# A change to a kernel

A Trainium2 kernel in raw Bass. Each change is traced through the code before it is run; then its result is given, and at the end why.

## The inputs

From the reference program:

~~~python
D_MODEL = 1024
BATCH = 1
SEQ = 128
DEPTH = 2
DEC_BATCH = 1
DEC_SEQ = 512
PAST_LEN = 128
GRID_W = 64
EPS = 1e-6
HG_HEADS = 8
HG_DK = 64
HG_DV = 64
HG_CHUNK = 32
FORGET_FLOOR = 1e-6
MLA_HEADS = 8
MLA_Q_LORA = 384
MLA_KV_LORA = 256
MLA_NOPE = 64
MLA_ROPE = 32
MLA_V = 64
MLA_SCALE = (MLA_NOPE + MLA_ROPE) ** -0.5
ROPE_AXIS_DIM = MLA_ROPE // 2
ROPE_BASE = 10000.0
Q_BLOCK = 128
MIX_WIDTH = HG_HEADS * HG_DV + MLA_HEADS * MLA_V
IN_WIDTHS = (HG_HEADS * HG_DK, HG_HEADS * HG_DK, HG_HEADS * HG_DK, HG_HEADS * HG_DV, HG_HEADS * HG_DV, MLA_Q_LORA, MLA_KV_LORA, MLA_ROPE)
IN_WIDTH = 3 * HG_HEADS * HG_DK + 2 * HG_HEADS * HG_DV + MLA_Q_LORA + MLA_KV_LORA + MLA_ROPE
PEER_HEADS = 8
PEER_NKEYS = 128
PEER_EXPERTS = PEER_NKEYS * PEER_NKEYS
PEER_DQ = 256
PEER_TOPK = 16
TOK_BLOCK = 128
kernel_name = 'hymba_hgrn2_mla_peer_diffusion_step'
~~~

The reference program's inputs, by name, type and shape:

~~~text
x_prompt: float32 [1, 128, 1024]
x_sample: float32 [1, 512, 1024]
cache_ckv: float32 [1, 2, 128, 256]
cache_kpe: float32 [1, 2, 128, 32]
state_hgrn: float32 [1, 2, 2, 8, 64, 64]
c: float32 [1, 1024]
c_ctx: float32 [1024]
w_ada: float32 [2, 1024, 6144]
b_ada: float32 [2, 6144]
norm_mix: float32 [2, 1024]
w_in: float32 [2, 1024, 3232]
hgrn_lb_logits: float32 [2, 2, 512]
hgrn_norm: float32 [2, 64]
mla_q_norm: float32 [2, 384]
mla_wqb: float32 [2, 384, 768]
mla_kv_norm: float32 [2, 256]
mla_wkvb: float32 [2, 256, 1024]
w_out: float32 [2, 1024, 1024]
norm_ffn: float32 [2, 1024]
peer_wq: float32 [2, 1024, 2048]
peer_keys: float32 [2, 2, 8, 128, 128]
peer_u: float32 [2, 16384, 1024]
peer_v: float32 [2, 16384, 1024]
final_norm: float32 [1024]
~~~

## The kernel

This version passes the check below. Parts that the changes do not touch are left out, as marked.

~~~python
from contextlib import ExitStack
import numpy as np
import concourse.bass as bass
from concourse import mybir
ALU = mybir.AluOpType
ACT = mybir.ActivationFunctionType
AX = mybir.AxisListType
F32 = mybir.dt.float32
I32 = mybir.dt.int32
U32 = mybir.dt.uint32
U8 = mybir.dt.uint8
P = 128
D = 1024
KC = D // P
DEPTH = 2
EPS = 1e-6
FLOOR = 1e-6
SEQ, DEC, PAST = 128, 512, 128
TILES = (SEQ // P, DEC // P)
PASSES = [(g, l) for l in range(DEPTH) for g in range(2)]
NT = [TILES[g] for g, _ in PASSES]
U0 = [sum(NT[:p]) for p in range(4)]
NU = sum(NT)
H, DK = 8, 64
# ... lines 25 to 30 left out
WR = 3
GR = 10
CU = 2
CV = 2
WG = 16
NG = P // WG
WCH = 2
# ... lines 38 to 54 stand in the diff
    def add(name, us, *args, need=None, pace=1.0):
        out.append(((name, *args), us * pace, need))
    for i in range(N_ADA // ADA):
        add("ada", 10, 0, i)
    add("adafin", 1, 0)
    for p, (g, l) in enumerate(PASSES):
        nt, u0, big = NT[p], U0[p], 3.5 if g else 1
        for b, (t0, t1) in enumerate(BATCHES[p]):
# ... lines 63 to 69 left out
                add("adafin", 1, 1)
            if b == 0:
                add("small", 0, p)
# ... lines 73 to 82 stand in the diff
        add("latT", 3 * nt, p)
        add("kn", 10 * big, p)
        add("va", 4 * big, p)
        for t in range(nt):
# ... lines 87 to 137 left out
        step, us = (trunk[i] if w == 0 else nxt)[:2]
# ... lines 139 to 147 left out
PLAN = plan()
# ... lines 149 to 151 left out
def raises(step):
# ... lines 153 to 157 left out
    if name == "norm":
        n = 4 if a[2] else 2
        return {"ms": 1, "rt": 1, "xn": 1, "tp": n, "te": n}
# ... lines 161 to 170 stand in the diff
        p = a[0]
        n = 2 * NT[p] + PASSES[p][0]
        return {"tp": n, "te": n}
    if name in ("kn", "va"):
        n = H if name == "kn" else NT[a[0]] + PASSES[a[0]][0]
# ... lines 176 to 209 left out
    for step in PLAN + [("end",)]:
# ... lines 211 to 215 left out
PLACE = {step: k for k, step in enumerate(PLAN)}
def before(k, name):
    return TALLY[k].get(name, 0)
def after(step, name):
    return TALLY[PLACE[step] + 1].get(name, 0)
def weight_tiles():
    out = []
    for k, step in enumerate(PLAN):
        name, a = step[0], step[1:]
        it, wu = before(k, "it"), before(k, "wu")
# ... lines 226 to 237 left out
        for i, (array, index) in enumerate(srcs):
# ... lines 239 to 243 left out
    for k, step in enumerate(PLAN):
        if step[0] in ("u", "v"):
# ... lines 246 to 250 left out
WEIGHTS = weight_tiles()
GATHERS = gathers()
# ... lines 253 to 255 left out
def build(nc, A, O):
    with ExitStack() as ctx:
        def sb(name, shape, dt=F32):
            return ctx.enter_context(nc.sbuf_tensor(name, shape, dt))
# ... lines 260 to 265 left out
        hT = sb("hT", [P, KC, DEC])
        hflat = hT[:, :, :].rearrange("p a b -> p (a b)")
        cqT = hT[:, 0:3, :]
        ckvT = hflat[:, 1536:2816].rearrange("p (a b) -> p a b", a=2)
        mT = hflat[:, 3072:4096].rearrange("p (c t) -> p c t", t=P)
        wring = sb("wring", [P, WR, KC, P])
        wqb = sb("wqb", [P, 3, H * DQ])
        wkvb = sb("wkvb", [P, 2, H * P])
# ... lines 274 to 285 stand in the diff
        att = V
        GT = sb("GT", [P, 4, 512])
        qpT = GT[:, :, :].rearrange("p a b -> p (a b)").rearrange("p (a t) -> p a t", t=P)
# ... lines 289 to 296 left out
        Pn = lat[:, 0:1280].rearrange("p (b k) -> p b k", b=2)
        PT = lat[:, 1280:2560].rearrange("p (b a t) -> p b a t", b=2, t=P)
# ... lines 299 to 313 stand in the diff
        nrm = sb("nrm", [P, DEPTH, 2, KC])
        mods = sb("mods", [P, DEPTH, N_ADA, 2])
# ... lines 316 to 350 left out
        pp = ps("pp", [P, 2, 1024])
# ... lines 352 to 356 left out
        s_sw = sem("s_sw")
        s_wb = sem("s_wb")
        s_keys = sem("s_keys")
        s_Sst = sem("s_Sst")
# ... lines 361 to 365 left out
        C = {name: sem("s_" + name) for name in (
# ... lines 367 to 369 left out
            "tp",
            "te",
            "td",
            "wu",
            "mods",
# ... lines 375 to 384 stand in the diff
            "mx",
            "pv",
# ... lines 387 to 398 left out
            "rb",
            "y",
# ... lines 401 to 411 stand in the diff
            for dst, src in consts:
                sp.dma_start(dst, src).then_inc(s_const, 16)
            n = 0
            for k, step in enumerate(PLAN):
                name, a = step[0], step[1:]
                while n < len(WEIGHTS) and WEIGHTS[n][3] == k:
                    array, index, _, _ = WEIGHTS[n]
                    if n >= WR:
                        which, value = WEIGHTS[n - WR][2]
                        sp.wait_ge(C[which], value)
                    src = A[array]
                    for i in index:
                        src = src[i]
                    dst = wring[:, n % WR, :, 0:src.shape[2]] if src.shape[2] < P else wring[:, n % WR]
                    sp.dma_start(dst, src).then_inc(s_w[n % WR], 16)
                    n += 1
                if name == "small":
                    p, = a
                    g, l = PASSES[p]
                    if p:
                        sp.wait_ge(C["it"], after(("score", p - 1, NT[p - 1] - 1), "it"))
                        sp.wait_ge(C["tk"], U0[p])
                        sp.wait_ge(C["tp"], after(("soft", U0[p] - 1), "tp"))
                    sp.dma_start(qrow[:, :], A["qrow"][l]).then_inc(s_sw, 16)
                    sp.dma_start(kvrow[:, :], A["kvrow"][l]).then_inc(s_sw, 16)
# ... lines 437 to 454 stand in the diff
                elif name == "va":
                    p = a[0]
                    sp.wait_ge(C["it"], before(k + 1, "it"))
                    sp.dma_start(keysT, A["keys"][PASSES[p][1]]).then_inc(s_keys, 16)
                elif name == "y":
                    i = a[0] - (NU - 5)
                    if i == 0:
                        sp.wait_ge(C["it"], after(("sc", 3, NT[3] - 1, H - 1), "it"))
                        sp.wait_ge(C["td"], before(len(PLAN), "td"))
                        sp.dma_start(frow, A["frow"]).then_inc(s_frow, 16)
                    sp.wait_ge(C["y"], i + 1)
                    sp.dma_start(O["y"][i], yt[:, i % 2, :]).then_inc(s_yst[i % 2], 16)
            sp.wait_ge(s_out, 16 * 4)
            sp.wait_ge(s_Sst, 16 * 2)
            sp.wait_ge(s_yst[0], 16 * 3)
            sp.wait_ge(s_yst[1], 16 * 2)
        @block.gpsimd
        def _(pool):
            pool.iota(iota16[:, :], [[1, TOPK]], base=0, channel_multiplier=0,
                      allow_small_or_imprecise_dtypes=True).then_inc(s_const, 16)
            for n, (u, col, table, _) in enumerate(GATHERS):
                if table == "peer_u":
                    rows = eidx[:, u % 3, col:col + 1]
                    if col % TOPK == 0:
                        pool.wait_ge(C["eh"], H * u + col // TOPK + 1)
                else:
                    rows = eidxT[:, u % 3, token(col):token(col) + 1]
                    if col == 0:
                        pool.wait_ge(C["te"], after(("soft", u), "te"))
                if n >= GR:
                    which, value = GATHERS[n - GR][3]
# ... lines 486 to 494 left out
        def _(pe):
# ... lines 496 to 504 left out
            def pair(by):
                n = len(items)
                if n >= 2:
                    pe.wait_ge(C[items[n - 2][0]], items[n - 2][1])
                freed[by] += 1
                items.append((by, freed[by]))
                return pp[:, n % 2, :]
            def transposes(pieces, signal=True):
                n = len(banks)
                if n >= 2:
                    pe.wait_ge(C[banks[n - 2][0]], banks[n - 2][1])
                freed["te"] += 1
                banks.append(("te", freed["te"]))
                for i, piece in enumerate(pieces):
                    m = piece.shape[1]
                    ins = nc.tensor.transpose(tb[0:m, n % 2, i * P:(i + 1) * P], piece, ident[:, :])
                ins.then_inc(C["tp"], 1)
                return n % 2
            def copied():
                pe.wait_ge(C["te"], freed["te"])
# ... lines 525 to 531 left out
            def norm(k, p, t, which):
                pe.wait_ge(C["xn"], before(k, "xn") + 1)
                for i in range(2):
                    transposes([xn[:, (4 * i + c) * P:(4 * i + c + 1) * P] for c in range(4)])
                if which:
                    copied()
                    for i in range(2):
                        transposes([mT[:, 4 * i + c, :] for c in range(4)])
            def project(k, p, b, j):
                t0, t1 = BATCHES[p][b]
                if j == 0:
# ... lines 543 to 597 stand in the diff
                pe.wait_ge(C["cn"], before(k, "cn"))
                pe.wait_ge(s_sw, 16 * n_small(p))
                for t in range(NT[p]):
                    transposes([cq[:, t, i * P:(i + 1) * P] for i in range(3)])
                for t in range(NT[p] + g):
                    transposes([ckv[:, t, i * P:(i + 1) * P] for i in range(2)] + [kpe[:, t, :]])
                copied()
            def keys_T(k, p):
                keys = (NT[p] + PASSES[p][0]) * P
                pe.wait_ge(s_wb, 32 * (p + 1))
                for hh in range(H):
                    b = pair("ia")
                    for k0 in range(0, keys, 512):
                        kn = min(512, keys - k0)
# ... lines 612 to 615 left out
            def values(k, p):
# ... lines 617 to 624 left out
            def queries(k, p, t):
# ... lines 626 to 637 left out
            def scores(k, p, t, hh):
# ... lines 639 to 677 left out
                project_chunk(i, "id", lambda out, w, m, c: nc.tensor.matmul(
                    out, m, w, start=(c == 0), stop=(c == KC - 1)))
# ... lines 680 to 682 left out
                project_chunk(i, "ia", lambda out, w, m, c: nc.tensor.matmul(
                    out, w, m, start=(c == 0), stop=(c == KC - 1)))
            def sub_key_scores(k, p, t):
# ... lines 686 to 693 left out
            def modulation(k, l, i):
                out = pair("id")
                for j in range(ADA):
                    wt = wtile()
# ... lines 698 to 701 left out
            def sum_v(k, u, c):
# ... lines 703 to 706 left out
                cols = [c * CV + i for i in range(CV)]
                rows = [landed(pe, "peer_v", u, col) for col in cols]
                for half in range(2):
                    for col, row in zip(cols, rows):
                        q, i = col % 4, col // 4
                        at = 32 * (col % (2 * WG)) + 31 - i
# ... lines 713 to 717 left out
            def soft(k, u):
                pe.wait_ge(C["ix"], u + 1)
                transposes([idxf])
            def gelu(k, u):
                pe.wait_ge(C["wv"], u + 1)
                transposes([gl[:, :]])
            def finish(k, u):
                p = max(q for q in range(4) if U0[q] <= u)
# ... lines 726 to 733 stand in the diff
                    do[step[0]](k, *step[1:])
        @block.scalar
        def _(act):
            def got_t(n):
                act.wait_ge(C["tp"], n + 1)
                return tb[:, n % 2, :].rearrange("p (c t) -> p c t", t=P)
            def got_pair(n):
                act.wait_ge(C["it"], n + 1)
                return pp[:, n % 2, :]
            def copy(dst, src, **kw):
                return nc.scalar.activation(dst, src, ACT.Copy, **kw)
            def root(k, dst, src):
                act.wait_ge(C["ms"], before(k, "ms") + 1)
                nc.scalar.activation(dst, src, ACT.Sqrt).then_inc(C["rt"], 1)
            def norm(k, p, t, which):
                g, l = PASSES[p]
                if which == 0 and t == 0:
                    act.wait_ge(C["mods"], l + 1)
                root(k, st[:, 2:3], st[:, 1:2])
                n = before(k, "tp")
                for i in range(2):
# ... lines 755 to 761 stand in the diff
                if which:
                    u = U0[p] + t
                    if u >= 2:
                        act.wait_ge(C["gu"], H * TOPK * (u - 1))
                    for i in range(2):
                        src = got_t(n + 2 + i)
                        copy(h2[:, u % 2, 512 * i:512 * (i + 1)].rearrange("p (c t) -> p c t", t=P), src)\
                            .then_inc(C["te"], 1)
            def project(k, p, b, j):
                g = PASSES[p][0]
                t0, t1 = BATCHES[p][b]
                nt, w = t1 - t0, (t1 - t0) * P
                src = got_pair(before(k, "it"))
                nat = src.rearrange("p (t n) -> p t n", n=P)[:, 0:nt, :]
                cols = slice(t0 * P, t1 * P)
# ... lines 777 to 782 left out
                elif j < 20:
                    ins = nc.scalar.activation(GT[:, t0:t1, (j - 16) * P:(j - 15) * P], nat, ACT.Silu)
                elif j < 23:
                    ins = copy(cq[:, t0:t1, (j - 20) * P:(j - 19) * P], nat)
                elif j < 25:
                    ins = copy(ckv[:, g + t0:g + t1, (j - 23) * P:(j - 22) * P], nat)
# ... lines 789 to 804 stand in the diff
                for t in range(NT[p] + PASSES[p][0]):
                    src = got_t(n)
                    n += 1
                    copy(ckvT[:, :, t * P:(t + 1) * P], src[:, 0:2, :])
                    copy(kT[64:96, :, t * P:(t + 1) * P],
                         src[0:ROPE, 2:3, :].to_broadcast([ROPE, H, P])).then_inc(C["te"], 1)
            def keys_T(k, p):
                keys = (NT[p] + PASSES[p][0]) * P
                for hh in range(H):
                    copy(kT[0:64, hh, 0:keys], got_pair(before(k, "it") + hh)[0:64, 0:keys]).then_inc(C["ia"], 1)
            def values(k, p):
                for t in range(NT[p] + PASSES[p][0]):
                    copy(vatt[:, t, :], got_pair(before(k, "it") + t)[:, 0:512]).then_inc(C["ia"], 1)
            def queries(k, p, t):
                b = got_pair(before(k, "it"))
                copy(qn.rearrange("p (a n) -> p a n", a=2), b.rearrange("p (a n) -> p a n", a=2)[:, :, 0:QL])\
                    .then_inc(C["ia"], 1)
                for i in range(2):
                    copy(QT[0:DQ, 4 * i:4 * i + 4, :], got_t(before(k, "tp") + i)[0:DQ, :, :]).then_inc(C["te"], 1)
            def scores(k, p, t, hh):
                keys = (NT[p] + PASSES[p][0]) * P
                b = got_pair(before(k, "it"))
                if hh == 0:
                    act.wait_ge(s_out, 32 * (PASSES[p][1] + 1))
# ... lines 829 to 834 left out
            def head(k, p, t, hh):
# ... lines 836 to 841 left out
            def output(k, p, t, step):
# ... lines 843 to 872 left out
            def place(u, group):
# ... lines 874 to 877 left out
                dst = wz[:, at:at + 32 * WG].rearrange("p (i q z) -> p i q z", q=4, z=32)[:, :, :, 0]
                src = wvT[:, :].rearrange("p (q i) -> p i q", q=4)[:, n * group:n * group + n, :]
# ... lines 880 to 896 left out
            do = {"norm": norm, "inp": project, "hg": recurrence, "hgfin": out_norm, "latn": latents, "latT": latents_T,
# ... lines 898 to 904 left out
        def _(dve):
            v = nc.vector
            linked = 0
            def link(ins):
                nonlocal linked
                linked += 1
                ins.then_inc(c_dve, 1)
                dve.wait_ge(c_dve, linked)
            def rms(k, src, junk, s, n):
                link(v.tensor_tensor_reduce(junk, src, src, 1.0, 0.0, ALU.mult, ALU.add, s[:, 0:1]))
                v.tensor_scalar(s[:, 1:2], s[:, 0:1], 1.0 / n, EPS, ALU.mult, ALU.add).then_inc(C["ms"], 1)
                dve.wait_ge(C["rt"], before(k, "rt") + 1)
                link(v.reciprocal(s[:, 3:4], s[:, 2:3]))
            def norm(k, p, t, which):
# ... lines 919 to 936 stand in the diff
                        f = sigq[:, 4 + 4 * d + a, t0 * P:t1 * P]
# ... lines 938 to 1019 stand in the diff
                link(v.tensor_reduce(st8[:, 0, :], sq, AX.X, ALU.add))
                v.tensor_scalar(st8[:, 1, :], st8[:, 0, :], 1.0 / DK, EPS, ALU.mult, ALU.add).then_inc(C["ms"], 1)
                dve.wait_ge(C["rt"], before(k, "rt") + 1)
                link(v.reciprocal(st8[:, 3, :], st8[:, 2, :]))
                link(v.tensor_tensor(ov, ov, st8[:, 3, :].unsqueeze(2).to_broadcast([P, H, DK]), ALU.mult))
                link(v.tensor_tensor(ov, ov, hrow[:, l, :].unsqueeze(1).to_broadcast([P, H, DK]), ALU.mult))
                v.tensor_tensor(o[:, t, :], o[:, t, :], GT[:, t, :], ALU.mult).then_inc(C["hg"], 1)
            def rotate(vec, n, cos, sin):
                x1, x2 = vec[:, :, 0, :], vec[:, :, 1, :]
                tmp = [rt[:, i, 0:n * 8].rearrange("p (a b) -> p a b", b=8) for i in range(4)]
# ... lines 1030 to 1035 left out
            def latents(k, p):
                g, nt = PASSES[p][0], NT[p]
                dve.wait_ge(s_sw, 16 * n_small(p))
# ... lines 1039 to 1098 left out
                v.tensor_tensor(x[:, g + t, :], x[:, g + t, :], xn[:, :], ALU.add).then_inc(C["id"], 1)
# ... lines 1100 to 1157 left out
            def gelu(k, u):
# ... lines 1159 to 1175 left out
            def result(k, u):
# ... lines 1177 to 1182 left out
                v.scalar_tensor_tensor(out, x[:, i, :], sty[:, 3:4], frow, ALU.mult, ALU.mult).then_inc(C["y"], 1)
            def modulation(k, l, i):
# ... lines 1185 to 1187 left out
                v.tensor_tensor(mods[:, l, js, :], pp[:, n % 2, 0:2 * ADA].rearrange("p (j c) -> p j c", c=2),
                                bada[:, l, js].unsqueeze(2).to_broadcast([P, ADA, 2]), ALU.add).then_inc(C["id"], 1)
            def modulation_end(k, l):
                dve.wait_ge(C["id"], before(k, "id"))
                for which in range(2):
                    a = Am[:, l, which, :, :]
                    link(v.tensor_scalar(a, mods[:, l, (3 * which + 1) * KC:(3 * which + 2) * KC, :], 1.0, None, ALU.add))
                    ins = v.tensor_tensor(a, a, nrm[:, l, which, :].unsqueeze(2).to_broadcast([P, KC, 2]), ALU.mult)
                    if which == 0:
                        link(ins)
# ... lines 1198 to 1204 stand in the diff
                ins = v.tensor_tensor(lt[:, i], lbl[:, :, i, :], top, ALU.subtract)
                if i == 0:
                    link(ins)
# ... lines 1208 to 1210 left out
            link(v.reciprocal(lt[:, 3], lt[:, 3]))
            link(v.tensor_tensor(lt[:, 0], lt[:, 0], lt[:, 3], ALU.mult))
            link(v.tensor_tensor(lt[:, 1], lt[:, 1], lt[:, 3], ALU.mult))
            link(v.tensor_tensor(lb[:, :, 0, :], lt[:, 0], lt[:, 0], ALU.subtract))
# ... lines 1215 to 1222 stand in the diff
                    do[step[0]](k, *step[1:])
def kernel(**inputs):
    import concourse.bacc as _bacc
# ... lines 1226 to 1229 left out
    def rows(a):
# ... lines 1231 to 1236 left out
    mk = masks()
# ... lines 1238 to 1268 left out
    A = {k: nc.dram_tensor(f"in_{k}", v.shape, mybir.dt.from_np(v.dtype), kind="ExternalInput").ap()
         for k, v in arrays.items()}
    O = {k: nc.dram_tensor(f"out_{k}", s, F32, kind="ExternalOutput").ap() for k, s in outs.items()}
# ... lines 1272 to 1274 left out
    state = r["out_state"].transpose(0, 2, 3, 1, 4).reshape(1, DEPTH, 2, H, DK, DK)
    return (y[None, :SEQ], y[None, SEQ:], r["out_ckv"][None], r["out_kpe"][None], state)
~~~

## The check

Each version is built for the chip and then run in the instruction-level simulator with its race detector on. The run must end, and the outputs must be finite and agree with the reference within bounds. A version can fail by a data race, a semaphore race, a deadlock, NaN or inf, wrong values, a read of memory that it has not written, or a refusal by the build. The simulator fills memory that was never written with NaN and refuses most reads of bytes that still belong to an earlier tile.

## Change 1, to the kernel above

~~~diff
--- before.py
+++ after.py
@@ -38,17 +38,16 @@
 PACE = 1.6
 NCU = H * TOPK // CU
 NCV = H * TOPK // CV
-LEVELS = (4, 8, 16, 32, 64)
+LEVELS = (1, 2, 4, 8, 16, 32, 64)
+MERGED = 5
 LV = len(LEVELS) + 2
 BATCHES = [[(0, 1)], [(0, 4)], [(0, 1)], [(0, 3), (3, 4)]]
 def masks():
     s, t = np.arange(P)[:, None], np.arange(P)[None, :]
-    out = np.zeros((2, 1 + len(LEVELS), P, P), np.int32)
-    for d in range(2):
-        a, b = (s, t) if d == 0 else (t, s)
-        out[d, 0] = (s // 4 == t // 4) & (a <= b)
-        for i, c in enumerate(LEVELS):
-            out[d, 1 + i] = (s // (2 * c) == t // (2 * c)) & (a // c % 2 == 0) & (b // c % 2 == 1)
+    out = np.zeros((2, 3, P, P), np.int32)
+    out[0, 0] = s == t
+    for i, c in enumerate(LEVELS[:MERGED]):
+        out[(i + 1) // 3, (i + 1) % 3] = (s // (2 * c) == t // (2 * c)) & (s // c % 2 != t // c % 2)
     return out
 def trunk_steps():
     out = []
@@ -73,10 +72,9 @@
             add("fgate", 4, p, b)
             for t in range(t0, t1):
                 for m in range(LV):
-                    add("hg", 7.5, p, 0, t, m)
-        for t in reversed(range(nt)):
-            for m in range(LV):
-                add("hg", 7.5, p, 1, t, m)
+                    add("hg", 4.5, p, t, m)
+        if g:
+            add("hgS", 5, p)
         for t in range(nt):
             add("hgfin", 4, p, t)
         add("latn", 3 + 3 * nt, p)
@@ -161,10 +159,16 @@
     if name == "inp":
         return {"it": 1, "ia": 1}
     if name == "hg":
-        out = {"it": 1, "id": 1, "lv": (2, *[1] * (LV - 2), 0)[a[3]]}
-        return out | ({"tp": 1, "te": 1, "o": 1, "S": 1, "hgn": 1} if a[3] == LV - 1 else {})
+        m = a[2]
+        if m == LV - 1:
+            return {"it": 1, "ia": 1, "tp": 2, "te": 2, "o": 1}
+        return {"it": 1, "id" if m <= MERGED else "ia": 1, "lv": 1, "hk": int(m == 0)}
+    if name == "hgS":
+        return {"S": 1}
+    if name == "fgate":
+        return {"fg": 1}
     if name == "hgfin":
-        return {"ms": 1, "rt": 1, "hg": 1}
+        return {"ms": 1, "rt": 1, "hg": 1} | ({"it": 1, "id": 1} if PASSES[a[0]][0] else {})
     if name == "latn":
         return {"ms": 1, "rt": 1, "cn": 1}
     if name == "latT":
@@ -274,12 +278,15 @@
         keysT = wkvb[:, :, :].rearrange("p c (s k) -> p (c s) k", k=NK)
         U = sb("U", [P, 7680])
         sigq = U[:, 0:6144].rearrange("p (a t) -> p a t", t=DEC)
-        Pt = U[:, 6144:6656].rearrange("p (g t) -> p g t", t=P)
-        Xt = U[:, 6656:7168].rearrange("p (g t) -> p g t", t=P)
+        Kt = U[:, 6144:7168].rearrange("p (d g t) -> p d g t", d=2, t=P)
         wqbf = wqb[:, :, :].rearrange("p a b -> p (a b)")
         QP = wqbf[:, 0:1024].rearrange("p (b g t) -> p b g t", b=2, t=P)
         KX = wqbf[:, 1024:2048].rearrange("p (b g t) -> p b g t", b=2, t=P)
-        Asb = wkvb[:, 0, :].rearrange("p (e g t) -> p e g t", e=2, t=P)
+        Pt = wkvb[:, 0, :].rearrange("p (d g t) -> p d g t", d=2, t=P)
+        Xt = wkvb[:, 1, :].rearrange("p (d g t) -> p d g t", d=2, t=P)
+        Asb = hflat[:, 3072:4096].rearrange("p (a t) -> p a t", t=P)
+        Uc = hflat[:, 0:2048].rearrange("p (d t n) -> p d t n", d=2, t=4)
+        hT1 = hflat[:, 2048:3072].rearrange("p (c t) -> p c t", t=P)
         kT = U[:, 0:5120].rearrange("p (h k) -> p h k", h=H)
         vatt = U[:, 5120:7680].rearrange("p (a n) -> p a n", n=512)
         V = sb("V", [P, 4, 512])
@@ -299,15 +306,16 @@
         idxf = lat[:, 2816:2944]
         xn = sb("xn", [P, D])
         rt = xn[:, 0:512].rearrange("p (i n) -> p i n", i=4)
-        KTn = xn[:, 0:512].rearrange("p (g t) -> p g t", t=P)
-        Kt = xn[:, 512:1024].rearrange("p (g t) -> p g t", t=P)
+        KTn = xn[:, :].rearrange("p (d g t) -> p d g t", d=2, t=P)
         ring = sb("ring", [P, GR, D])
         h2 = sb("h2", [P, 2, D])
         wz = sb("wz", [P, 2 * 32 * WG + 32])
         wvT = sb("wvT", [P, P])
         S = sb("S", [P, 2, 4, DK])
         ident = sb("ident", [P, P])
-        mk = sb("mk", [P, 2, 6, P], U8)
+        mk = sb("mk", [P, 6, P], U8)
+        one = sb("one", [P, 1])
+        Dt = sb("Dt", [P, 2, 4, 4])
         rope = sb("rope", [P, 2, 4, 16])
         cond = sb("cond", [P, KC, 2])
         bada = sb("bada", [P, DEPTH, N_ADA])
@@ -375,10 +383,11 @@
             "ms",
             "rt",
             "xn",
+            "fg",
+            "hk",
             "lv",
             "o",
             "S",
-            "hgn",
             "hg",
             "cn",
             "qr",
@@ -401,11 +410,19 @@
         )}
         consts = [(ident[:, :], A["ident"]), (cond[:, :, :], A["cond"]), (bada[:, :, :], A["b_ada"]),
                   (nrm[:, :, :, :], A["nrm"]), (lbl[:, :, :, :], A["lbl"]), (x[:, :, :], A["x"]),
-                  (U[:, 0:2 * 6 * P].bitcast(I32).rearrange("p (d m t) -> p d m t", d=2, t=P), A["masks"]),
+                  (U[:, 0:6 * P].bitcast(I32).rearrange("p (d m t) -> p d m t", d=2, t=P), A["masks"]),
                   (rope[:, :, :, :], A["rope"]), (hrow[:, :, :], A["hrow"])]
         CONST = 16 * len(consts)
         def n_small(p):
             return sum(2 + 3 * PASSES[i][0] for i in range(p + 1))
+        def both(a, b):
+            return bass.AP(a.tensor, a.offset, [a.ap[0], [b.offset - a.offset, 2], *a.ap[1:]])
+        def halves(arr, d, c):
+            return arr[:, d].rearrange("p g (n two c) -> p (g n) two c", two=2, c=c)
+        def state_in(t, d, nt):
+            first = t == 0 if d == 0 else t == nt - 1
+            src = S[:, d].rearrange("p g n -> p (g n)") if first else Uc[:, d, t - 1 if d == 0 else t + 1]
+            return src.rearrange("p (g n) -> p g n", n=DK)
         block = ctx.enter_context(nc.Block())
         @block.sync
         def _(sp):
@@ -437,18 +454,17 @@
                     if g:
                         sp.dma_start(ckv[:, 0, :], A["cache_ckv"][l]).then_inc(s_sw, 16)
                         sp.dma_start(kpe[:, 0, :], A["cache_kpe"][l]).then_inc(s_sw, 16)
-                        sp.wait_ge(s_Sst, 16 * (l + 1))
                         sp.dma_start(S[:, :, :, :], A["state"][l]).then_inc(s_sw, 16)
                 elif name == "latn":
                     p, = a
                     g, l = PASSES[p]
-                    sp.wait_ge(C["it"], after(("hg", p, 1, 0, LV - 1), "it"))
+                    sp.wait_ge(C["it"], after(("hg", p, NT[p] - 1, LV - 1), "it"))
                     sp.dma_start(wkvb[:, :, :], A["wkvb"][l]).then_inc(s_wb, 16)
                     sp.dma_start(wqb[:, :, :], A["wqb"][l]).then_inc(s_wb, 16)
                     if g:
                         continue
-                    sp.wait_ge(C["S"], before(k, "S"))
-                    sp.dma_start(O["state"][l], S[:, :, :, :]).then_inc(s_Sst, 16)
+                    sp.wait_ge(C["ia"], after(("hg", p, 0, LV - 1), "ia"))
+                    sp.dma_start(O["state"][l], Uc[:, :, 0, :].rearrange("p d (g n) -> p d g n", n=DK)).then_inc(s_Sst, 16)
                     sp.wait_ge(C["cn"], before(k, "cn") + 1)
                     sp.dma_start(O["ckv"][l], ckv[:, 0, :]).then_inc(s_out, 16)
                     sp.dma_start(O["kpe"][l], kpe[:, 0, :]).then_inc(s_out, 16)
@@ -543,55 +559,75 @@
                     copied()
                 wt = wtile()
                 out = pair("ia")
+                h = hT if b == 0 else hT1
                 if j < 12:
                     n = (t1 - t0) * P
                     for c in range(KC):
-                        ins = nc.tensor.matmul(out[:, 0:n], wt[:, c, :], hT[:, c, t0 * P:t1 * P],
+                        ins = nc.tensor.matmul(out[:, 0:n], wt[:, c, :], h[:, c, 0:n],
                                                start=(c == 0), stop=(c == KC - 1))
                 else:
                     m = P if j < N_IN - 1 else ROPE
                     for t in range(t0, t1):
                         for c in range(KC):
-                            ins = nc.tensor.matmul(out[:, (t - t0) * P:(t - t0) * P + m], hT[:, c, t * P:(t + 1) * P],
+                            ins = nc.tensor.matmul(out[:, (t - t0) * P:(t - t0) * P + m], h[:, c, (t - t0) * P:(t - t0 + 1) * P],
                                                    wt[:, c, 0:m], start=(c == 0), stop=(c == KC - 1))
                 ins.then_inc(C["it"], 1)
-            def recurrence(k, p, d, t, m):
-                lv = before(PLACE["hg", p, d, t, 0], "lv")
+            def recurrence(k, p, t, m):
+                lv = before(PLACE["hg", p, t, 0], "lv")
+                cols = slice(t * P, (t + 1) * P)
+                rows = [slice(0, 64), slice(64, 128)]
                 if m == 0:
-                    pe.wait_ge(C["ia"], freed["ia"])
-                out = pair("id")
-                pe.wait_ge(C["lv"], lv + m + 1)
+                    pe.wait_ge(C["hk"], before(k, "hk") + 1)
+                    out = pair("id")
+                    for gg in range(4):
+                        for d in range(2):
+                            for e, r in enumerate(rows):
+                                ins = nc.tensor.matmul(out[:, e * 512 + gg * P:e * 512 + (gg + 1) * P], Kt[r, d, gg, :],
+                                                       sigq[r, gg, cols], start=(d == 0), stop=(d == 1))
+                    ins.then_inc(C["it"], 1)
+                    return
                 if m < LV - 1:
+                    out = pair("id" if m <= MERGED else "ia")
+                    pe.wait_ge(C["lv"], lv + m)
+                    for gg in range(4):
+                        for e, r in enumerate(rows):
+                            ins = nc.tensor.matmul(out[:, e * 512 + gg * P:e * 512 + (gg + 1) * P],
+                                                   KX[r, m % 2, gg, :], QP[r, m % 2, gg, :], start=True, stop=True)
+                    ins.then_inc(C["it"], 1)
+                    return
+                out = pair("ia")
+                pe.wait_ge(C["id"], after(("hg", p, t, MERGED), "id"))
+                pe.wait_ge(C["ia"], after(("hg", p, t, LV - 2), "ia"))
+                for hh in range(H):
+                    gg, e = hh // 2, hh % 2
+                    ins = nc.tensor.matmul(out[:, hh * DK:(hh + 1) * DK], Asb[:, 4 * e + gg, :],
+                                           V[:, t, hh * DK:(hh + 1) * DK], start=True, stop=True)
+                ins.then_inc(C["o"], 1)
+                pe.wait_ge(C["lv"], lv + LV - 1)
+                transposes([KX[:, 0, gg, :] for gg in range(4)])
+                transposes([QP[:, 0, gg, :] for gg in range(4)])
+                copied()
+                for d in range(2):
                     for gg in range(4):
                         for e in range(2):
-                            r = slice(64 * e, 64 * e + 64)
-                            ins = nc.tensor.matmul(out[:, e * 512 + gg * P:e * 512 + (gg + 1) * P],
-                                                   KX[r, (lv + m) % 2, gg, :], QP[r, (lv + m) % 2, gg, :],
-                                                   start=True, stop=True)
-                    ins.then_inc(C["it"], 1)
+                            hh = 2 * gg + e
+                            at = 512 + 256 * d + gg * DK
+                            ins = nc.tensor.matmul(out[64 * e:64 * e + 64, at:at + DK], KTn[:, d, gg, 64 * e:64 * e + 64],
+                                                   V[:, t, hh * DK:(hh + 1) * DK], start=True, stop=True)
+                ins.then_inc(C["it"], 1)
+            def from_state(k, p, t):
+                if not PASSES[p][0]:
                     return
-                last = (lv + m) % 2
-                transposes([KX[:, last, gg, :] for gg in range(4)])
-                pe.wait_ge(C["hgn"], before(k, "hgn") + 1)
-                if before(k, "S"):
-                    pe.wait_ge(C["S"], before(k, "S"))
-                if PASSES[p][0]:
-                    pe.wait_ge(s_sw, 16 * n_small(p))
-                for gg in range(4):
-                    for e in range(2):
-                        hh = 2 * gg + e
-                        r = slice(64 * e, 64 * e + 64)
-                        dst = out[:, e * 512 + gg * DK:e * 512 + (gg + 1) * DK]
-                        nc.tensor.matmul(dst, Asb[:, e, gg, :], V[:, t, hh * DK:(hh + 1) * DK], start=True, stop=False)
-                        ins = nc.tensor.matmul(dst, QP[r, last, gg, :], S[r, d, gg, :], start=False, stop=True)
-                ins.then_inc(C["o"], 1)
-                copied()
-                for gg in range(4):
-                    for e in range(2):
-                        hh = 2 * gg + e
-                        ins = nc.tensor.matmul(out[64 * e:64 * e + 64, 256 + gg * DK:256 + (gg + 1) * DK],
-                                               KTn[:, gg, 64 * e:64 * e + 64], V[:, t, hh * DK:(hh + 1) * DK],
-                                               start=True, stop=True)
+                out = pair("id")
+                pe.wait_ge(s_sw, 16 * n_small(p))
+                pe.wait_ge(C["S"], before(k, "S"))
+                for hh in range(H):
+                    gg, e = hh // 2, hh % 2
+                    r = slice(64 * e, 64 * e + 64)
+                    for d in range(2):
+                        ins = nc.tensor.matmul(out[:, 512 * e + gg * DK:512 * e + (gg + 1) * DK],
+                                               sigq[r, 4 + 4 * d + gg, t * P:(t + 1) * P],
+                                               state_in(t, d, NT[p])[r, gg, :], start=(d == 0), stop=(d == 1))
                 ins.then_inc(C["it"], 1)
             def latents_T(k, p):
                 g = PASSES[p][0]
@@ -726,8 +762,8 @@
                 gate_row(1, *PASSES[p])
             pe.wait_ge(s_const, CONST + 16)
             pe.wait_ge(s_cond, 1)
-            do = {"norm": norm, "inp": project, "hg": recurrence, "latT": latents_T, "kn": keys_T, "va": values,
-                  "q": queries, "sc": scores, "pv": head, "outp": output, "wq": peer_queries, "score": sub_key_scores,
+            do = {"norm": norm, "inp": project, "hg": recurrence, "hgfin": from_state, "latT": latents_T, "kn": keys_T,
+                  "va": values, "q": queries, "sc": scores, "pv": head, "outp": output, "wq": peer_queries, "score": sub_key_scores,
                   "ada": modulation, "soft": soft, "gelu": gelu, "v": sum_v, "fin": finish}
             for k, step in enumerate(PLAN):
                 if step[0] in do:
@@ -755,7 +791,10 @@
                     src = got_t(n + i)
                     for c in range(4):
                         kc = 4 * i + c
-                        dst = mT[:, kc, :] if which else hT[:, kc, t * P:(t + 1) * P]
+                        if which:
+                            dst = mT[:, kc, :]
+                        else:
+                            dst = hT[:, kc, t * P:(t + 1) * P] if t < BATCHES[p][0][1] else hT1[:, kc, :]
                         ins = nc.scalar.activation(dst, src[:, c, :], ACT.Identity, scale=Am[:, l, which, kc, g:g + 1],
                                                    bias=mods[:, l, 3 * which * KC + kc, g:g + 1])
                     ins.then_inc(C["te"], 1)
@@ -789,16 +828,42 @@
                 else:
                     ins = copy(kpe[:, g + t0:g + t1, :], nat[:, :, 0:ROPE])
                 ins.then_inc(C["ia"], 1)
-            def recurrence(k, p, d, t, m):
-                if m == LV - 1:
-                    src = got_t(before(k, "tp"))
-                    copy(KTn[:, :, :], src).then_inc(C["te"], 1)
+            def recurrence(k, p, t, m):
+                cols = slice(t * P, (t + 1) * P)
+                if m == 0:
+                    act.wait_ge(C["fg"], before(k, "fg"))
+                    act.wait_ge(C["lv"], before(k, "lv"))
+                    f = [sigq[:, 4 + 4 * d:8 + 4 * d, cols] for d in range(2)]
+                    for d in range(2):
+                        nc.scalar.activation(Kt[:, d], f[d], ACT.Identity, scale=-1.0, bias=one[:, :])
+                    for d in range(2):
+                        copy(Pt[:, 1 - d], f[d])
+                    ins = nc.scalar.activation(Xt[:, :, :, :].rearrange("p d g t -> p (d g) t"), sigq[:, 4:12, cols],
+                                               ACT.Identity, scale=0.0, bias=one[:, :])
+                    ins.then_inc(C["hk"], 1)
+                elif m == LV - 1:
+                    n = before(k, "tp")
+                    for d in range(2):
+                        copy(KTn[:, d], got_t(n + d)).then_inc(C["te"], 1)
+                    src = got_pair(before(k, "it"))
+                    copy(o[:, t, :], src[:, 0:512])
+                    copy(Uc[:, :, t, :], src[:, 512:1024].rearrange("p (d n) -> p d n", d=2)).then_inc(C["ia"], 1)
+                elif m > MERGED:
+                    c = LEVELS[m - 1]
+                    src = got_pair(before(k, "it")).rearrange("p (a t) -> p a t", t=P)
+                    act.wait_ge(C["id"], after(("hg", p, t, MERGED), "id"))
+                    for i in range(P // c):
+                        j = i + 1 - 2 * (i % 2)
+                        ins = copy(Asb[c * i:c * i + c, :, c * j:c * j + c], src[c * i:c * i + c, :, c * j:c * j + c])
+                    ins.then_inc(C["ia"], 1)
             def latents(k, p):
                 root(k, st8[:, 2, :], st8[:, 1, :])
             def out_norm(k, p, t):
                 root(k, st8[:, 2, :], st8[:, 1, :])
             def latents_T(k, p):
                 n = before(k, "tp")
+                if not PASSES[p][0]:
+                    act.wait_ge(s_Sst, 16 * (PASSES[p][1] + 1))
                 for t in range(NT[p]):
                     copy(cqT[:, :, t * P:(t + 1) * P], got_t(n)[:, 0:3, :]).then_inc(C["te"], 1)
                     n += 1
@@ -919,18 +984,13 @@
                 g = PASSES[p][0]
                 if before(k, "tp"):
                     dve.wait_ge(C["tp"], before(k, "tp"))
+                if not which and t == BATCHES[p][-1][0] > 0:
+                    dve.wait_ge(C["it"], after(("hg", p, t - 1, LV - 1), "it"))
                 rms(k, x[:, g + t, :], xn[:, :], st, D)
                 v.tensor_scalar(xn[:, :], x[:, g + t, :], st[:, 3:4], None, ALU.mult).then_inc(C["xn"], 1)
             def forget(k, p, b):
                 g, l = PASSES[p]
                 t0, t1 = BATCHES[p][b]
-                if b == 0:
-                    if g:
-                        dve.wait_ge(s_sw, 16 * n_small(p))
-                    else:
-                        if l:
-                            dve.wait_ge(s_Sst, 16 * l)
-                        link(v.memset(S[:, :, :, :], 0.0))
                 dve.wait_ge(C["ia"], before(k, "ia"))
                 for d in range(2):
                     for a in range(4):
@@ -938,82 +998,96 @@
                         ins = v.tensor_scalar(f, f, omlb[:, d, l, a:a + 1], lb[:, d, l, a:a + 1], ALU.mult, ALU.add)
                 link(ins)
                 f = sigq[:, 4:12, t0 * P:t1 * P]
-                link(v.tensor_scalar(f, f, FLOOR, None, ALU.max))
-            def recurrence(k, p, d, t, step):
-                first = PLACE["hg", p, d, t, 0]
+                v.tensor_scalar(f, f, FLOOR, None, ALU.max).then_inc(C["fg"], 1)
+            def recurrence(k, p, t, step):
+                first = PLACE["hg", p, t, 0]
                 lv, it = before(first, "lv"), before(k, "it")
                 cols = slice(t * P, (t + 1) * P)
-                qt, ft = sigq[:, 0:4, cols], sigq[:, 4 + 4 * d:8 + 4 * d, cols]
-                hi, lo = (1, 0) if d == 0 else (0, 1)
+                qt = sigq[:, 0:4, cols]
                 def double(c):
-                    e = c - 1 if d == 0 else 0
-                    pv = Pt[:, :, :].rearrange("p g (n two c) -> p (g n) two c", two=2, c=c)
-                    xv = Xt[:, :, :].rearrange("p g (n two c) -> p (g n) two c", two=2, c=c)
+                    pb, pf, xb, xf = halves(Pt, 0, c), halves(Pt, 1, c), halves(Xt, 0, c), halves(Xt, 1, c)
                     m = 4 * P // (2 * c)
-                    link(v.tensor_tensor(xv[:, :, lo, :], xv[:, :, lo, :], pv[:, :, hi, e:e + 1].to_broadcast([P, m, c]),
-                                         ALU.mult))
-                    link(v.tensor_tensor(pv[:, :, hi, :], pv[:, :, hi, :], pv[:, :, lo, e:e + 1].to_broadcast([P, m, c]),
-                                         ALU.mult))
+                    dst = both(xb[:, :, 1, :], xf[:, :, 0, :])
+                    end = both(pb[:, :, 0, 0:1], pf[:, :, 1, c - 1:c])
+                    link(v.tensor_tensor(dst, dst, end.to_broadcast([P, 2, m, c]), ALU.mult))
+                    dst = both(pb[:, :, 0, :], pf[:, :, 1, :])
+                    end = both(pb[:, :, 1, 0:1], pf[:, :, 0, c - 1:c])
+                    link(v.tensor_tensor(dst, dst, end.to_broadcast([P, 2, m, c]), ALU.mult))
                 def operands(m):
-                    n = lv + m
-                    if m >= 2:
-                        dve.wait_ge(C["it"], after(("hg", p, d, t, m - 2), "it"))
-                    if m == 0:
-                        link(v.reciprocal(KX[:, n % 2], Pt[:, :, :]))
-                        link(v.tensor_tensor(KX[:, n % 2], KX[:, n % 2], Kt[:, :, :], ALU.mult))
-                    else:
-                        link(v.tensor_tensor(KX[:, n % 2], Xt[:, :, :], Kt[:, :, :], ALU.mult))
-                    v.tensor_tensor(QP[:, n % 2], Pt[:, :, :], qt, ALU.mult).then_inc(C["lv"], 1)
+                    c = LEVELS[m - 1]
+                    if m >= 3:
+                        dve.wait_ge(C["it"], after(("hg", p, t, m - 2), "it"))
+                    elif before(first, "o"):
+                        dve.wait_ge(C["it"], before(first, "it") - 2 + m)
+                    kb = KX[:, m % 2].rearrange("p g (n two c) -> p (g n) two c", two=2, c=c)
+                    qb, q, pb, pf = [arr.rearrange("p g (n two c) -> p g n two c", two=2, c=c)
+                                     for arr in (QP[:, m % 2], qt, Pt[:, 0], Pt[:, 1])]
+                    xb, xf = halves(Xt, 0, c), halves(Xt, 1, c)
+                    v.tensor_tensor(kb[:, :, 0, :], xf[:, :, 0, :], halves(Kt, 0, c)[:, :, 0, :], ALU.mult)
+                    link(v.tensor_tensor(kb[:, :, 1, :], xb[:, :, 1, :], halves(Kt, 1, c)[:, :, 1, :], ALU.mult))
+                    v.tensor_tensor(qb[:, :, :, 0, :], pb[:, :, :, 0, :], q[:, :, :, 0, :], ALU.mult)
+                    v.tensor_tensor(qb[:, :, :, 1, :], pf[:, :, :, 1, :], q[:, :, :, 1, :], ALU.mult).then_inc(C["lv"], 1)
+                def through():
+                    dve.wait_ge(C["it"], after(("hg", p, t, LV - 3), "it"))
+                    v.tensor_copy(Dt[:, 0, t, :], Pt[:, 1, :, P - 1])
+                    v.tensor_copy(Dt[:, 1, t, :], Pt[:, 0, :, 0])
+                    for d in range(2):
+                        v.tensor_tensor(sigq[:, 4 + 4 * d:8 + 4 * d, cols], Pt[:, 1 - d], qt, ALU.mult)
+                    link(v.tensor_tensor(KX[:, 0], Xt[:, 1], Kt[:, 0], ALU.mult))
+                    v.tensor_tensor(QP[:, 0], Xt[:, 0], Kt[:, 1], ALU.mult).then_inc(C["lv"], 1)
                 def merge(m):
                     dve.wait_ge(C["it"], it + 1)
-                    for e in range(2):
-                        src = pp[:, it % 2, 512 * e:512 * (e + 1)].rearrange("p (g t) -> p g t", t=P)
-                        if m == 0:
-                            ins = v.tensor_tensor(Asb[:, e], src, mk[:, d, 0, :].unsqueeze(1).to_broadcast([P, 4, P]),
-                                                  ALU.mult)
-                        else:
-                            ins = v.copy_predicated(Asb[:, e], mk[:, d, m, :].unsqueeze(1).to_broadcast([P, 4, P]), src)
-                        if e == 0:
-                            link(ins)
+                    src = pp[:, it % 2, :].rearrange("p (a t) -> p a t", t=P)
+                    where = mk[:, m, :].unsqueeze(1).to_broadcast([P, 2 * 4, P])
+                    if m == 0:
+                        if before(k, "o"):
+                            dve.wait_ge(C["o"], before(k, "o"))
+                        ins = v.tensor_tensor(Asb[:, :, :], src, where, ALU.mult)
+                    else:
+                        ins = v.copy_predicated(Asb[:, :, :], where, src)
                     ins.then_inc(C["id"], 1)
                     dve.wait_ge(C["id"], before(k, "id") + 1)
+                if step == LV - 1:
+                    return
                 if step == 0:
-                    v.tensor_scalar(Kt[:, :, :], ft, -1.0, 1.0, ALU.mult, ALU.add)
-                    v.tensor_copy(Pt[:, :, :], ft)
-                    link(v.memset(Xt[:, :, :], 1.0))
-                    double(1)
-                    double(2)
-                    operands(0)
-                if step < LV - 1:
+                    dve.wait_ge(C["hk"], before(k, "hk") + 1)
+                else:
+                    double(LEVELS[step - 1])
+                if step < len(LEVELS):
                     operands(step + 1)
-                    dve.wait_ge(C["lv"], lv + step + 2)
+                else:
+                    through()
+                if step <= MERGED:
                     merge(step)
-                    if step < len(LEVELS):
-                        double(LEVELS[step])
-                    return
-                dve.sem_inc(C["hgn"], 1)
-                dve.wait_ge(C["o"], before(k, "o") + 1)
-                e = P - 1 if d == 0 else 0
-                link(v.tensor_tensor(S[:, d], S[:, d], Pt[:, :, e:e + 1].to_broadcast([P, 4, DK]), ALU.mult))
-                n = it
-                dve.wait_ge(C["it"], n + 1)
-                ov = o[:, t, :].rearrange("p (g e n) -> p g e n", e=2, n=DK)
-                for e in range(2):
-                    src = pp[:, n % 2, 512 * e:512 * e + 256].rearrange("p (g n) -> p g n", n=DK)
-                    if d == 0:
-                        v.tensor_copy(ov[:, :, e, :], src)
-                    else:
-                        v.tensor_tensor(ov[:, :, e, :], src, ov[:, :, e, :], ALU.add)
-                for e in range(2):
-                    r = slice(64 * e, 64 * e + 64)
-                    uv = pp[r, n % 2, 256:512].rearrange("p (g n) -> p g n", n=DK)
-                    link(v.tensor_tensor(S[r, d], uv, S[r, d], ALU.add))
-                dve.sem_inc(C["S"], 1)
-                dve.sem_inc(C["id"], 1)
+            def states(k, p):
+                nt = NT[p]
+                dve.wait_ge(s_sw, 16 * n_small(p))
+                dve.wait_ge(C["ia"], after(("hg", p, nt - 1, LV - 1), "ia"))
+                tmp = xn[:, 0:512].rearrange("p (d g n) -> p d g n", d=2, n=DK)
+                for i in range(nt - 1):
+                    tb_ = nt - 1 - i
+                    old = S[:, :, :, :] if i == 0 else both(state_in(i, 0, nt), state_in(tb_, 1, nt))
+                    new = both(Uc[:, 0, i], Uc[:, 1, tb_]).rearrange("p d (g n) -> p d g n", n=DK)
+                    decay = both(Dt[:, 0, i], Dt[:, 1, tb_]).unsqueeze(3).to_broadcast([P, 2, 4, DK])
+                    link(v.tensor_tensor(tmp, old, decay, ALU.mult))
+                    ins = v.tensor_tensor(new, tmp, new, ALU.add)
+                    if i + 1 < nt - 1:
+                        link(ins)
+                ins.then_inc(C["S"], 1)
+                dve.wait_ge(C["S"], before(k, "S") + 1)
             def out_norm(k, p, t):
                 l = PASSES[p][1]
                 if before(k, "tp"):
                     dve.wait_ge(C["tp"], before(k, "tp"))
+                if t == 0:
+                    dve.wait_ge(C["ia"], after(("hg", p, NT[p] - 1, LV - 1), "ia"))
+                if PASSES[p][0]:
+                    n = before(k, "it")
+                    dve.wait_ge(C["it"], n + 1)
+                    src = pp[:, n % 2, :].rearrange("p (e m) -> p e m", e=2)[:, :, 0:256]
+                    dst = o[:, t, :].rearrange("p (g e n) -> p e g n", e=2, n=DK)
+                    v.tensor_tensor(dst, src.rearrange("p e (g n) -> p e g n", n=DK), dst, ALU.add).then_inc(C["id"], 1)
+                    dve.wait_ge(C["id"], before(k, "id") + 1)
                 ov = o[:, t, :].rearrange("p (h n) -> p h n", n=DK)
                 sq = xn[:, 0:512].rearrange("p (h n) -> p h n", n=DK)
                 link(v.tensor_tensor(sq, ov, ov, ALU.mult))
@@ -1198,7 +1272,8 @@
                 ins.then_inc(C["mods"], 1)
             link(v.memset(wz[:, :], 0.0))
             dve.wait_ge(s_const, CONST + 16)
-            link(v.tensor_copy(mk[:, :, :, :], U[:, 0:2 * 6 * P].bitcast(I32).rearrange("p (d m t) -> p d m t", d=2, t=P)))
+            link(v.memset(one[:, :], 1.0))
+            link(v.tensor_copy(mk[:, :, :], U[:, 0:6 * P].bitcast(I32).rearrange("p (m t) -> p m t", t=P)))
             top = lt[:, 2]
             link(v.tensor_tensor(top, lbl[:, :, 0, :], lbl[:, :, 1, :], ALU.max))
             for i in range(DEPTH):
@@ -1215,8 +1290,8 @@
             link(v.tensor_tensor(lt[:, 2], lt[:, 0], lt[:, 1], ALU.add))
             link(v.tensor_tensor(lb[:, :, 1, :], lt[:, 2], lt[:, 0], ALU.subtract))
             link(v.tensor_scalar(omlb[:, :, :, :], lb[:, :, :, :], -1.0, 1.0, ALU.mult, ALU.add))
-            do = {"norm": norm, "fgate": forget, "hg": recurrence, "hgfin": out_norm, "latn": latents, "q": queries,
-                  "sc": scores, "pv": head, "outp": output, "topk": topk, "soft": soft, "u": dots, "gelu": gelu,
+            do = {"norm": norm, "fgate": forget, "hg": recurrence, "hgS": states, "hgfin": out_norm, "latn": latents,
+                  "q": queries, "sc": scores, "pv": head, "outp": output, "topk": topk, "soft": soft, "u": dots, "gelu": gelu,
                   "fin": finish, "y": result, "ada": modulation, "adafin": modulation_end}
             for k, step in enumerate(PLAN):
                 if step[0] in do:
~~~

### Trace

1. Hunks in order.
- Constants: `LEVELS` has 7 entries, `MERGED = 5`, `LV = 9`; `masks` is `[2,3,P,P]`.
- Plan: `hg` loses its direction; `hgS` is added for g=1.
- `raises`: `fg`, `hk`, `S`, `lv`, `ia` and `id` counts change.
- Buffers: Kt at U 6144:7168; Pt/Xt in wkvb; Asb, Uc and hT1 in hflat; KTn fills xn; `one`, `Dt` and a smaller `mk` are added.
- Helpers: `both`, `halves`, `state_in`.
- SP: the state load loses a wait; the state store reads Uc.
- PE: `project` reads hT or hT1; new `recurrence` and `from_state`.
- ACT: norm destination, `recurrence`, an `s_Sst` wait in `latents_T`.
- DVE: a norm wait, `forget`, `recurrence`, `states`, `out_norm`, preamble, dispatch.

2. Counts of one tile. `operands(step + 1)` runs at steps 0..6 and gives 7 `lv` increments; `through` at step 7 gives the eighth. `raises` gives one for each of m=0..7. PE waits `lv + m` at level m, and `lv + LV - 1` = lv+8 before the transposes. `merge` runs at steps 0..5 (`id`), and ACT increments `ia` at 6, 7 and 8. PE asks `pair("id" if m <= MERGED else "ia")`, with `pair("ia")` at 8. The last step has two transpose groups and two `te` copies. The counts agree.

3. Is the arithmetic right? `copy(Pt[:, 1 - d], f[d])` puts forward f in Pt[1] and backward f in Pt[0]. Level c=1: kb half 0 = 1·Kt forward, qb half 1 = f[t]·q, which is the pair s=t-1. `double(1)`: xf half 0 is multiplied by pf[1, c-1], xb half 1 by pb[0, 0], pf half 1 by pf[0, c-1], pb half 0 by pb[1, 0]. Xt is updated before Pt changes, and both are linked. At c=64 the same gives whole-tile products; `through` copies `Pt[:, 1, :, P - 1]` and `Pt[:, 0, :, 0]`. The diagonal is the sum over d of Kt·q, with start/stop over d. Correct.

4. Is Asb fully covered? The masks hold s==t and c=1,2,4,8,16. ACT copies c=32: i=0 to columns 32:64, i=1 to 0:32, i=2 to 96:128, i=3 to 64:96; c=64: two blocks. Partition starts are 0, 32, 64, 96. Everything else was set by the multiply with the diagonal mask, on fully written PSUM. Flattening `(d m t)` 2×3 gives mask indices 0..5, and the masks are symmetric. Covered.

5. Can KX/QP be overwritten early? Level 3 reuses slot 1 and waits for `it` of level 1; level 7 waits for level 5; `through` uses slot 0 and waits `LV - 3` = level 6. Next tile, m=1: `before(first, "it") - 1` includes the old level 7, slot 1's last reader. m=2 waits for the full count, including the state products issued after the transposes of slot 0. Closed by `- 2 + m`.

6. Can ACT's refill of Kt, Pt, Xt hit readers? `act.wait_ge(C["lv"], before(k, "lv"))` covers `through` of the last tile; DVE is strict FIFO. PE's read of Kt at m=0 is older than `merge(0)`, which waited `it+1`. At a new pass, wkvb held weights and keys read by PE. ACT waits `fg`, whose producer waited the projections' `ia`, behind PE's in-order work. The next `wkvb` load waits for the last `hg`'s `it`, itself behind PE's wait on `lv`.

7. hflat. Asb 3072:4096, Uc 0:2048, hT1 2048:3072: disjoint. Pass 1 projects all four tiles before `hg`. Pass 3 projects tiles 0..2 from hT; tile 3 goes to hT1 with `h[:, c, 0:n]`, n=128, so Uc of tiles 0..2 survives. `merge(0)` waits for `it+1`, hence all projections, and for `o` before rewriting Asb. Uc is written after `got_pair`. cqT and ckvT (0:2816) overwrite Uc in `latents_T`: for g=0 `act.wait_ge(s_Sst, ...)` closes the store; for g=1 `from_state` precedes PE's transposes, whose `tp` ACT waits for.

8. xn. KTn takes all 1024 columns. Pass 3, tile 3's norm would overwrite what tile 2's products read; `after(("hg", p, t - 1, LV - 1), "it")` holds with t=3. The chain `3 == 3 > 0` is true, and false for passes with one batch. `states` and `out_norm` wait for the last tile's `ia`, which follows `it`.

9. PSUM. Levels put e=0 and e=1 (row tiles 0 and 64) in separate banks. At step 8 o fills columns 0:512 and the states 512:1024, rows 0:64 and 64:128. `from_state` accumulates d=0 then d=1 within one row tile; e picks the bank. Starts clear bits only, and each group closes before another start in its bank. At m=0 the e loop lies inside d, yet e is a different bank, so both groups stay intact. DVE and ACT read different slots from the one PE writes, held by `pair`. The Trainium skill allows one read over several banks, so the 1024-wide merge is legal; each DVE instruction has one PSUM tensor input.

10. Access patterns. `both` gives [P,2,m,c], at most three free dimensions; qb has g, n, c. The partition entry is unchanged. For Uc the distance is 1024+256·(tb_-i): 1792, 1280, 768; S at i=0 is read whole. ACT's `scale=0.0` reads finite f, giving exactly 1.

11. States with nt=4. i=0 updates Uc[0,0] and Uc[1,3] from S; i=1 Uc[0,1] and Uc[1,2] from their neighbours; i=2 Uc[0,2] and Uc[1,1]. `state_in` for t=0..3 reads S, Uc[0,0], Uc[0,1], Uc[0,2], mirrored for d=1. tmp is linked before its read. `S` is incremented once. For g=0 the initial state is zero, so storing Uc[:, :, 0] is the result.

12. Removed waits. `forget` no longer waits for `s_sw`; `states`, PE and `latents` do. The state load dropped `s_Sst`, but the store no longer reads S; old S readers precede `it` of score p-1. The removed memset served only the old S recurrence. The o buffer moves to ACT, and the DVE reads it behind `ia`.

13. `one` is memset before all DVE steps; ACT reads it after `fg`. Dt is written in `through` before `states` reads it on the same engine, with links between. Space shrinks: `mk` loses 768 bytes, `one` and `Dt` add 132.

14. Deadlock? At steps 0 to 5 of a tile, each wait between engines names an earlier step, or the same step in the order ACT `hk`, PE `it`, DVE `id`. Step 7: `through` needs PE step 6, which needs slot release from step 4. Step 8: PE needs `ia` of 6 and 7 from ACT, which need `id` of 5. No cycle. The left-out tally and plan bodies are not visible.

15. Weighing: no fault found. The riskiest new access is Uc and Asb inside hT while pass 3 still has tile 3 to project; `h = hT if b == 0 else hT1` closes it, with the norm wait for xn. The remaining doubt is in unprinted lines and in the builder's handling of `both`. The forecast is a pass.

Verdict before the run: it passes the check (chance of passing: 77 in 100).

### Result

The version passed the check. It also gave the right result on a Trainium2 chip.

## Why change 1 passed

A near version failed with a data race:

~~~text
PsumBankConflict: PSUM bank conflict (core 0): PE WRITE(pp) and the earlier PE WRITE(pp) both use PSUM bank 4, partitions 0-31, and nothing orders them: the earlier instruction is PE instruction #2650 and engine PE is only synchronized with PE instructions through #2648. PSUM collision: two Tensor Engine matmuls from different row tiles (stationary operands at SBUF partitions 0 and 64, tiling mode 64x128) write the same PSUM bank quadrant (partitions 0-127 and 0-127) without ordering. The PE array runs different row tiles of one tiling mode concurrently; on trn2 this is NRT error 1004 (PSUM_COLLISION) at 4 or more fp32 columns per matmul and silently wrong sums at 1-2 columns.
[cut]
~~~

From that version to this one:

~~~diff
--- before.py
+++ after.py
@@ -626,5 +626,6 @@
                     r = slice(64 * e, 64 * e + 64)
                     for d in range(2):
-                        ins = nc.tensor.matmul(out[:, hh * DK:(hh + 1) * DK], sigq[r, 4 + 4 * d + gg, t * P:(t + 1) * P],
+                        ins = nc.tensor.matmul(out[:, 512 * e + gg * DK:512 * e + (gg + 1) * DK],
+                                               sigq[r, 4 + 4 * d + gg, t * P:(t + 1) * P],
                                                state_in(t, d, NT[p])[r, gg, :], start=(d == 0), stop=(d == 1))
                 ins.then_inc(C["it"], 1)
@@ -1084,5 +1085,7 @@
                     n = before(k, "it")
                     dve.wait_ge(C["it"], n + 1)
-                    v.tensor_tensor(o[:, t, :], pp[:, n % 2, 0:512], o[:, t, :], ALU.add).then_inc(C["id"], 1)
+                    src = pp[:, n % 2, :].rearrange("p (e m) -> p e m", e=2)[:, :, 0:256]
+                    dst = o[:, t, :].rearrange("p (g e n) -> p e g n", e=2, n=DK)
+                    v.tensor_tensor(dst, src.rearrange("p e (g n) -> p e g n", n=DK), dst, ALU.add).then_inc(C["id"], 1)
                     dve.wait_ge(C["id"], before(k, "id") + 1)
                 ov = o[:, t, :].rearrange("p (h n) -> p h n", n=DK)
~~~

The riskiest place is `from_state`. Its operands are `sigq[r, ...]` and `state_in(...)[r, gg, :]`, with `r = slice(64 * e, 64 * e + 64)`. Even and odd heads therefore run as two row tiles, starting at partitions 0 and 64, and nothing waits between them.

The near version wrote `out[:, hh * DK:(hh + 1) * DK]`. All eight heads fell in one 512-column fp32 bank. Its message names exactly this: stationary operands at partitions 0 and 64, tiling mode 64x128, one bank. The pair is likely a matmul of one head and one of the next, which has the other `e`.

The passing line writes `out[:, 512 * e + gg * DK:512 * e + (gg + 1) * DK]`. Row tile 0 gets columns 0 to 255 of the first bank, and row tile 64 gets columns 0 to 255 of the second. Matmuls that share a bank then share a row tile. `out_norm` follows with `[:, :, 0:256]` of each half and puts head `2 * gg + e` back in place through `"p (g e n) -> p e g n"`.

The rule is in the message and in the Trainium skill's PSUM page: different row tiles must not access one bank at the same time, and software has to ensure it. The level matmuls and the m=0 products also split by `e * 512`.

The trace in hindsight. The forecast was right. Step 9 decided it: "`from_state` accumulates d=0 then d=1 within one row tile; e picks the bank". That is the property the near version lacked. Step 14 leaves the tally and plan bodies unseen; the pass settles its deadlock doubt for this build. It also settles step 15's doubt about `both`: the build accepted those patterns, and the chip gave the right result.

To carry over. When new matmuls of one tiling mode slice their operands at partitions 0 and 64, check that the two row tiles write different PSUM banks or different quadrants, unless a wait or an explicit drain orders them, and that the reader of the result follows the same bank layout.
